# A change to a kernel

A Trainium2 kernel in raw Bass. Each change is traced through the code before it is run; then its result is given, and at the end why.

## The inputs

From the reference program:

~~~python
D_MODEL = 1024
BATCH = 1
SEQ = 1024
DEPTH = 1
DEC_BATCH = 8
DEC_SEQ = 4
PAST_LEN = 8192
PAGE_SIZE = 128
D_A = D_MODEL // 2
H_A = 4
DK = D_A // H_A
DV = D_A // H_A
D_B = D_MODEL - D_A
POOL_WINDOWS = (2, 4, 8, 16)
POOL_GROUP = D_B // len(POOL_WINDOWS)
POOL_HIST = max(POOL_WINDOWS) - 1
D_MIX = D_A + D_B
D_IN = 4 * D_A + D_B
CHUNK = 64
N_EXPERTS = 32
TOP_K = 4
D_FF = 1024
SWIGLU_LIMIT = 7.0
SWIGLU_ALPHA = 1.702
EPS = 1e-6
kernel_name = "hymba_hgrn2_pool_moe_adaln_step"
_drawn_inputs = setup_inputs
def setup_inputs(seed: int = 0) -> dict:
    key = jax.random.key(seed)
    ks = jax.random.split(key, 24)
    f32 = jnp.float32
    nrm = lambda k, shp, s: jax.random.normal(k, shp, f32) * s
    return {
        "x_prompt": nrm(ks[0], (BATCH, SEQ, D_MODEL), 1.0),
        "x_sample": nrm(ks[1], (DEC_BATCH, DEC_SEQ, D_MODEL), 1.0),
        "state_hgrn": nrm(ks[2], (DEPTH, DEC_BATCH, H_A, DK, DV), 0.5),
        "state_pool": nrm(ks[3], (DEPTH, DEC_BATCH, POOL_HIST, D_B), 1.0),
        "c_prompt": nrm(ks[4], (BATCH, D_MODEL), 1.0),
        "c_sample": nrm(ks[5], (DEC_BATCH, D_MODEL), 1.0),
        "w_ada": nrm(ks[6], (DEPTH, D_MODEL, 6 * D_MODEL), 0.5 * D_MODEL ** -0.5),
        "b_ada": nrm(ks[7], (DEPTH, 6 * D_MODEL), 0.02),
        "norm1": 1.0 + nrm(ks[8], (DEPTH, D_MODEL), 0.02),
        "norm2": 1.0 + nrm(ks[9], (DEPTH, D_MODEL), 0.02),
        "w_in": nrm(ks[10], (DEPTH, D_MODEL, D_IN), D_MODEL ** -0.5),
        "lower_bounds": nrm(ks[11], (DEPTH + 1, D_A), 0.5),
        "hgrn_norm": 1.0 + nrm(ks[12], (DEPTH, H_A, DV), 0.02),
        "w_pool": nrm(ks[13], (DEPTH, len(POOL_WINDOWS), POOL_GROUP, POOL_GROUP), POOL_GROUP ** -0.5),
        "pool_scale": 1.0 + nrm(ks[14], (DEPTH, D_B), 0.1),
        "w_out": nrm(ks[15], (DEPTH, D_MIX, D_MODEL), D_MIX ** -0.5),
        "w_router": nrm(ks[16], (DEPTH, D_MODEL, N_EXPERTS), D_MODEL ** -0.5),
        "b_router": nrm(ks[17], (DEPTH, N_EXPERTS), 0.01),
        "w_gu": nrm(ks[18], (DEPTH, N_EXPERTS, D_MODEL, 2 * D_FF), D_MODEL ** -0.5),
        "b_gu": nrm(ks[19], (DEPTH, N_EXPERTS, 2 * D_FF), 0.02),
        "w_down": nrm(ks[20], (DEPTH, N_EXPERTS, D_FF, D_MODEL), D_FF ** -0.5),
        "b_down": nrm(ks[21], (DEPTH, N_EXPERTS, D_MODEL), 0.02),
        "final_norm": 1.0 + nrm(ks[22], (D_MODEL,), 0.02),
    }
def setup_inputs(seed=0):
    import zlib
    import numpy as np
    out = dict(_drawn_inputs(seed))
    spreads = {}
    factors = {'norm1': 3.156,
     'norm2': 3.0,
     'hgrn_norm': 5.531,
     'b_router': 20.056,
     'b_gu': 8.0,
     'b_down': 42.403,
     'final_norm': 7.897}
    for name, (base, spread) in spreads.items():
        noise = np.random.default_rng([zlib.crc32(name.encode()), seed]).standard_normal(out[name].shape)
        drawn = base * np.exp(spread * noise) if base else spread * noise
        out[name] = __import__('jax').numpy.asarray(drawn.astype(out[name].dtype))
    for name, factor in factors.items():
        out[name] = (out[name] * factor).astype(out[name].dtype)
    return out
~~~

## The kernel

This version passes the check below. Parts that the changes do not touch are left out, as marked.

~~~python
from contextlib import ExitStack
import concourse.bass as bass
from concourse import mybir
F32 = mybir.dt.float32
F32R = mybir.dt.float32r
I32 = mybir.dt.int32
U32 = mybir.dt.uint32
ALU = mybir.AluOpType
ACT = mybir.ActivationFunctionType
AX = mybir.AxisListType.X
P = 128
D = 1024
KT = D // P
# ... lines 14 to 23 left out
NC = 1 + NB
# ... lines 25 to 28 left out
FF = 1024
FT = FF // P
LIMIT = 7.0
ALPHA = 1.702
EPS = 1e-6
ITEM = 256
REGION = -(-NT // ITEM) * ITEM
SLOTS = E * REGION
ITEMS = E + NT * TOPK // ITEM
# ... lines 38 to 51 left out
def modulation(nc, a, scratch):
    NP = MODS * D // 512
    BUF = 3
    s = Signals(nc, "ada")
    with ExitStack() as ctx:
        def sb(name, shape, dt=F32):
            return ctx.enter_context(nc.sbuf_tensor(name, shape, dt))
        wada = [sb(f"wada{j}", [P, KT, 512]) for j in range(BUF)]
# ... lines 60 to 62 left out
        sig = sb("sig", [NC, D])
        ident = sb("identa", [P, P])
        cT = sb("cT", [P, KT * NC])
        blank = sb("blank", [P, SLOTS // P, 2], I32)
        pt = ctx.enter_context(nc.psum_tensor("pt", [P, 512], F32))
# ... lines 68 to 71 left out
        def _(sp):
            sp.dma_start(c9[0:1, :], a["c_prompt"]).then_inc(s["c_in"], 16)
            sp.dma_start(c9[1:NC, :], a["c_sample"]).then_inc(s["c_in"], 16)
            with sp.Fori(0, NP // BUF) as i:
                for j in range(BUF):
                    sp.wait_ge(s[f"w_free{j}"], i + 1)
                    sp.wait_ge(s[f"mod_free{j}"], i + 1)
                    cols = bass.ds((i * BUF + j) * 512, 512)
                    sp.dma_start(wada[j][:, :, :], w_view[:, :, cols]).then_inc(s[f"w_in{j}"], 16)
                    sp.dma_start(bada[j][:, :], a["b_ada"][0:1, cols].broadcast_to([NC, 512])).then_inc(s[f"b_in{j}"], 16)
# ... lines 82 to 93 left out
        def _(pe):
            for j in range(BUF):
                pe.sem_inc(s[f"w_free{j}"], 1)
            pe.wait_ge(s["ident"], 1)
            pe.wait_ge(s["c_silu"], 1)
            for k in range(KT):
                last = pe.transpose(pt[:, k * NC:(k + 1) * NC], sig[:, k * P:(k + 1) * P], ident[0:NC, 0:NC])
            last.then_inc(s["cT_ps"], 1)
            pe.wait_ge(s["cT"], 1)
            with pe.Fori(0, NP // BUF) as i:
                for j in range(BUF):
                    pe.wait_ge(s[f"w_in{j}"], i * 16 + 16)
                    pe.wait_ge(s[f"mod_free{j}"], i + 1)
                    for k in range(KT):
                        last = pe.matmul(pm[j][0:NC, :], cT[:, k * NC:(k + 1) * NC], wada[j][:, k, :],
                                         start=(k == 0), stop=(k == KT - 1))
                    last.then_inc(s[f"w_free{j}"], 1)
        @block.scalar
        def _(act):
            act.wait_ge(s["c_in"], 32)
            act.activation(sig[:, :], c9[:, :], ACT.Sigmoid).then_inc(s["c_sig"], 1)
# ... lines 115 to 121 left out
        def _(dve):
            for j in range(BUF):
                dve.sem_inc(s[f"mod_free{j}"], 1)
                dve.sem_inc(s[f"mod_out{j}"], 16)
            dve.wait_ge(s["c_sig"], 1)
            dve.tensor_tensor(sig[:, :], sig[:, :], c9[:, :], ALU.mult).then_inc(s["c_silu"], 1)
            dve.wait_ge(s["cT_ps"], 1)
            dve.tensor_copy(cT[:, :], pt[:, 0:KT * NC]).then_inc(s["cT"], 1)
            with dve.Fori(0, NP // BUF) as i:
                for j in range(BUF):
# ... lines 132 to 134 left out
                    dve.tensor_tensor(modt[j][:, :], pm[j][0:NC, :], bada[j][:, :], ALU.add).then_inc(s[f"mod{j}"], 1)
                    dve.engine_nop().then_inc(s[f"mod_free{j}"], 1)
    s.clear()
def mixing(nc, a, scratch, out, keep):
    s = Signals(nc, "mix")
    with ExitStack() as ctx:
        def sb(name, shape, dt=F32):
            return ctx.enter_context(nc.sbuf_tensor(name, shape, dt))
        probs, pdense = keep["probs"], keep["pdense"]
        ident = keep["ident"]
        w_in = sb("w_in", [P, KT, D_IN])
        w_out = sb("w_out", [P, KT, D])
        w_pool = sb("w_pool", [P, H, P])
        w_rt = sb("w_rt", [P, KT, E])
# ... lines 149 to 152 left out
        cols = sb("cols", [P, 3 * H])
# ... lines 154 to 170 left out
        hT = sb("hT", [P, KT * P])
# ... lines 172 to 183 left out
        mixT = sb("mixT", [P, KT * P])
# ... lines 185 to 206 left out
        pA, pB, pQ, pF, pV, pI, pG, pW = (ctx.enter_context(nc.psum_tensor(n, [P, 512], F32))
# ... lines 208 to 272 left out
        def pe_tile(pe, t, T, G, blocks, sample):
            done = t + 1
            pe.wait_ge(s["h1"], done)
            for kt in range(KT):
                bank = (pA, pB)[kt // 4]
                last = pe.transpose(bank[:, (kt % 4) * T:(kt % 4 + 1) * T], h[0:T, kt * P:(kt + 1) * P], ident[0:T, 0:T])
# ... lines 279 to 281 left out
            for bank, first, name in ((pF, HW, "f_mm"), (pQ, 0, "q_mm"), (pV, 4 * HW, "v_mm")):
                for m in range(H):
                    for kt in range(KT):
                        last = pe.matmul(bank[:, m * T:(m + 1) * T], w_in[:, kt, first + m * P:first + (m + 1) * P],
                                         hT[:, kt * T:(kt + 1) * T], start=(kt == 0), stop=(kt == KT - 1))
                last.then_inc(s[name], 1)
            for bank, first, name in ((pI, 2 * HW, "i_mm"), (pG, 3 * HW, "g_mm")):
                for kt in range(KT):
                    last = pe.matmul(bank[0:T, :], hT[:, kt * T:(kt + 1) * T], w_in[:, kt, first:first + HW],
                                     start=(kt == 0), stop=(kt == KT - 1))
# ... lines 292 to 309 left out
            for i in range(len(blocks)):
# ... lines 311 to 313 left out
                xl = lev[i % 2]
                for m in range(H):
                    last = pe.matmul(lvl_ps[(i + 1) % 2][0:T, m * T:(m + 1) * T], xl[:, m * T:(m + 1) * T],
                                     xl[:, m * T:(m + 1) * T], start=True, stop=True)
# ... lines 318 to 340 left out
            else:
# ... lines 342 to 352 left out
                for j in range(NB):
                    bank = (pG, pF)[j % 2]
                    if j >= 2:
                        pe.wait_ge(s["S_s"], H * (j - 1))
                    for m in range(H):
                        last = pe.matmul(bank[:, m * P:(m + 1) * P], kT[0:T, m * P:(m + 1) * P], Vz[:, j, m * P:(m + 1) * P], start=True, stop=True)
# ... lines 359 to 365 left out
            for n, bank in enumerate((pW, pQ)):
                for kt in range(KT):
                    last = pe.matmul(bank[0:T, :], mixT[:, kt * T:(kt + 1) * T], w_out[:, kt, n * 512:(n + 1) * 512],
                                     start=(kt == 0), stop=(kt == KT - 1))
                last.then_inc(s["out_mm"], 1)
            pe.wait_ge(s["h2"], done)
            for kt in range(KT):
                bank = (pA, pB)[kt // 4]
                last = pe.transpose(bank[:, (kt % 4) * T:(kt % 4 + 1) * T], h[0:T, kt * P:(kt + 1) * P], ident[0:T, 0:T])
# ... lines 375 to 377 left out
            for kt in range(KT):
                last = pe.matmul(pI[0:T, 0:E], hT[:, kt * T:(kt + 1) * T], w_rt[:, kt, :], start=(kt == 0), stop=(kt == KT - 1))
# ... lines 380 to 385 left out
        def _(pe):
# ... lines 387 to 389 left out
            pe.wait_ge(s["cols"], 1)
# ... lines 391 to 399 left out
        def act_norm(act, src, T, col, done, tag):
# ... lines 401 to 403 left out
            act.activation(rs[0:T, col:col + 1], ss[0:T, col:col + 1], ACT.Ln, scale=1.0 / D, bias=eps[0:T, :]).then_inc(s["ln" + tag], 1)
            act.wait_ge(s["ln" + tag], done)
            act.activation(rs[0:T, col:col + 1], rs[0:T, col:col + 1], ACT.Exp, scale=-0.5).then_inc(s["r" + tag], 1)
        def act_tile(act, t, T, G, blocks, sample):
# ... lines 408 to 412 left out
            act.activation(hT[:, 0:4 * T], pA[:, 0:4 * T], ACT.Copy).then_inc(s["hT_lo"], 1)
            act.wait_ge(s["f_mm"], done)
            act.activation(sgf[:, 0:n], pF[:, 0:n], ACT.Sigmoid).then_inc(s["sgf"], 1)
            act.wait_ge(s["q_mm"], done)
            act.activation(sgq[:, 0:n], pQ[:, 0:n], ACT.Sigmoid).then_inc(s["sgq"], 1)
            act.wait_ge(s["v_mm"], done)
            if not sample:
                act.wait_ge(s["carried"], done)
                act.activation(vx[:, :, HIST:HIST + T], pV[:, 0:n].rearrange("p (h t) -> p h t", h=H), ACT.Copy).then_inc(s["vx"], 1)
            act.wait_ge(s["i_mm"], done)
            act.activation(v[0:T, :], pI[0:T, :], ACT.Copy).then_inc(s["v"], 1)
            act.wait_ge(s["g_mm"], done)
            act.activation(gs[0:T, :], pG[0:T, :], ACT.Sigmoid).then_inc(s["sgg"], 1)
            if sample:
                act.activation(vtc, pV[:, 0:n], ACT.Copy).then_inc(s["vtc"], 1)
                act.activation(vxs[:, :, :, HIST:HIST + TS], pV[:, 0:n].rearrange("p (h b t) -> p h b t", h=H, b=NB), ACT.Copy)
                act.wait_ge(s["hist_ps"], 1)
                act.activation(vxs[:, :, :, 0:HIST], pB[:, 0:H * NB * HIST].rearrange("p (h b t) -> p h b t", h=H, b=NB), ACT.Copy).then_inc(s["vx"], 1)
                act.wait_ge(s["vrow_s_ps"], 1)
                act.activation(junk[0:NS, 0:HW], pA[0:NS, :], ACT.Copy).then_inc(s["vrow_s"], 1)
# ... lines 433 to 447 left out
            act.activation(kT[0:T, :], pW[0:T, :], ACT.Copy).then_inc(s["kT"], 1)
# ... lines 449 to 454 left out
            act.activation(rs[0:T, 2:2 + H], ss[0:T, 2:2 + H], ACT.Ln, scale=1.0 / P, bias=eps[0:T, :]).then_inc(s["lno"], 1)
            act.wait_ge(s["lno"], done)
            act.activation(rs[0:T, 2:2 + H], rs[0:T, 2:2 + H], ACT.Exp, scale=-0.5).then_inc(s["ro"], 1)
            act.wait_ge(s["oT_ps"], done)
            act.activation(mixT[:, 0:n], pA[:, 0:n], ACT.Copy).then_inc(s["oT"], 1)
# ... lines 460 to 462 left out
            act.activation(hT[:, 0:4 * T], pA[:, 0:4 * T], ACT.Copy).then_inc(s["h2T_lo"], 1)
            act.wait_ge(s["nmax"], done)
            act.activation(sm[0:T, 1:5], top[0:T, 0:TOPK], ACT.Exp, bias=sm[0:T, 0:1], accum_out=sm[0:T, 5:6]).then_inc(s["etop"], 1)
        @block.scalar
        def _(act):
            act.wait_ge(s["lbd"], 1)
            act.activation(lb[:, :], lbd[:, :], ACT.Sigmoid).then_inc(s["lb"], 1)
# ... lines 470 to 473 left out
            act.activation(junk[:, 0:HW], pB[:, :], ACT.Copy).then_inc(s["vrow"], 1)
# ... lines 475 to 481 left out
        def dve_tile(dve, t, T, G, blocks, sample):
# ... lines 483 to 489 left out
            dve.tensor_tensor(h[0:T, :], h[0:T, :], add1[0:T, :], ALU.add).then_inc(s["h1"], 1)
# ... lines 491 to 493 left out
            for m in range(H):
                last = dve.tensor_scalar(f[:, m * T:(m + 1) * T], sgf[:, m * T:(m + 1) * T], oml[:, m:m + 1], lb[:, m:m + 1], ALU.mult, ALU.add)
# ... lines 496 to 500 left out
            dve.tensor_tensor_scan(b[:, 0:n], rmask[:, 0:n], lf[:, 0:n], 0.0, ALU.mult, ALU.add).then_inc(s["b"], 1)
            dve.wait_ge(s["b"], done)
            bg = b[:, 0:n].rearrange("p (g c) -> p g c", c=G)
            dve.tensor_tensor(dk[:, 0:n].rearrange("p (g c) -> p g c", c=G), bg[:, :, G - 1:G].broadcast_to([P, n // G, G]), bg, ALU.subtract).then_inc(s["dk"], 1)
# ... lines 505 to 507 left out
            def take(i):
# ... lines 509 to 511 left out
                dve.sem_inc(s["met"], 1)
# ... lines 513 to 516 left out
            for i, B in enumerate(blocks):
# ... lines 518 to 521 left out
                dve.tensor_tensor(dl, border.broadcast_to(list(left.shape)), left, ALU.subtract)
                dve.tensor_tensor(dr, right, border.broadcast_to(list(left.shape)), ALU.subtract).then_inc(s["dlev"], 1)
# ... lines 524 to 529 left out
            if not sample:
                dve.wait_ge(s["S_mm"], done)
                for m in range(H):
                    last = dve.scalar_tensor_tensor(out=S[:, m * P:(m + 1) * P], in0=S[:, m * P:(m + 1) * P], scalar=eb[:, (m + 1) * T - 1:(m + 1) * T],
                                                    in1=pG[:, m * P:(m + 1) * P], op0=ALU.mult, op1=ALU.add)
# ... lines 535 to 542 left out
            for m in range(H):
                last = dve.tensor_scalar(mixT[:, n + m * T:n + (m + 1) * T], pV[:, m * T:(m + 1) * T], cols[:, 2 * H + m:2 * H + m + 1], None, ALU.mult)
            last.then_inc(s["pool_y"], 1)
            if sample:
                for j in range(NB):
                    dve.wait_ge(s["S_s_mm"], j + 1)
                    bank = (pG, pF)[j % 2]
                    for m in range(H):
                        c = m * NS + j * TS + TS - 1
                        dve.scalar_tensor_tensor(out=S0[:, j, m, :], in0=S0[:, j, m, :], scalar=eb[:, c:c + 1],
                                                 in1=bank[:, m * P:(m + 1) * P], op0=ALU.mult, op1=ALU.add).then_inc(s["S_s"], 1)
            for j, bank in enumerate((pW, pQ)):
                dve.wait_ge(s["out_mm"], 2 * t + j + 1)
                last = dve.tensor_tensor(h[0:T, j * 512:(j + 1) * 512], bank[0:T, :], gate1[0:T, j * 512:(j + 1) * 512], ALU.mult)
            last.then_inc(s["gated"], 1)
            dve.wait_ge(s["gated"], done)
            dve.tensor_tensor(x[0:T, :], x[0:T, :], h[0:T, :], ALU.add).then_inc(s["x1"], 1)
# ... lines 560 to 562 left out
            dve.tensor_tensor(h[0:T, :], h[0:T, :], add2[0:T, :], ALU.add).then_inc(s["h2"], 1)
# ... lines 564 to 566 left out
            dve.tensor_tensor(lg[0:T, :], pI[0:T, 0:E], b_rt[0:T, :], ALU.add).then_inc(s["lg"], 1)
            dve.wait_ge(s["lg"], done)
            dve.sem_inc(s["met"], 1)
# ... lines 570 to 588 left out
            dve.tensor_reduce(chosen[0:T, :], hot[0:T, :].rearrange("p (c e) -> p e c", c=TOPK), AX, ALU.add).then_inc(s["chosen"], 1)
            pd = pdense[0:T, bass.ds(t, 1), :] if not isinstance(t, int) else pdense[0:T, t:t + 1, :]
            dve.tensor_reduce(pos[0:T, :], hotp[0:T, :].rearrange("p (c e) -> p e c", c=TOPK), AX, ALU.add).then_inc(s["pd"], 1)
# ... lines 592 to 595 left out
            dve.tensor_tensor(pos[0:T, :], pV[0:T, 0:E], slot0[0:T, :], ALU.add).then_inc(s["pos"], 1)
# ... lines 597 to 599 left out
            dve.tensor_tensor(slot0[:, :], slot0[:, :], pV[:, E:2 * E], ALU.add).then_inc(s["rank_used"], 1)
            dve.wait_ge(s["hotpos"], done)
            dve.tensor_reduce(slotf[0:T, :], hot[0:T, :].rearrange("p (c e) -> p c e", c=TOPK), AX, ALU.add).then_inc(s["slotf"], 1)
# ... lines 603 to 608 left out
        def _(dve):
            dve.sem_inc(s["h2_out"], 16)
            dve.sem_inc(s["slotc_free"], 1)
# ... lines 612 to 617 left out
            dve.tensor_copy(cols[:, :], pA[:, 0:3 * H]).then_inc(s["cols"], 1)
            dve.wait_ge(s["cols"], 1)
            dve.tensor_tensor(lbd[:, :], cols[:, 0:H], cols[:, H:2 * H], ALU.subtract).then_inc(s["lbd"], 1)
            dve.wait_ge(s["lb"], 1)
            dve.tensor_scalar(oml[:, :], lb[:, :], -1.0, 1.0, ALU.mult, ALU.add)
            dve.wait_ge(s["rows_in"], 16 * 9)
            dve.scalar_tensor_tensor(out=mul1[:, :], in0=mul1[:, :], scalar=1.0, in1=x[:, :], op0=ALU.add, op1=ALU.mult)
            dve.scalar_tensor_tensor(out=mul2[:, :], in0=mul2[:, :], scalar=1.0, in1=h[:, :], op0=ALU.add, op1=ALU.mult).then_inc(s["x_free"], 1)
            dve.wait_ge(s["x_free"], 1)
            dve.wait_ge(s["consts"], 1)
            with dve.Fori(0, TILES) as t:
                dve_tile(dve, t, P, P, BLOCKS, False)
                dve.wait_ge(s["x1_out"], t * 16 + 16)
                dve.sem_inc(s["x_free"], 1)
            dve.wait_ge(s["rows_s"], 16 * (2 + 5 * NB))
            dve.scalar_tensor_tensor(out=mul1[0:NS, :], in0=mul1[0:NS, :], scalar=1.0, in1=x[0:NS, :], op0=ALU.add, op1=ALU.mult)
            dve.scalar_tensor_tensor(out=mul2[0:NS, :], in0=mul2[0:NS, :], scalar=1.0, in1=h[0:NS, :], op0=ALU.add, op1=ALU.mult).then_inc(s["rows_s_set"], 1)
# ... lines 635 to 641 left out
            dve.tensor_tensor(cnt[:, :], slot0[:, :], region0[:, :], ALU.subtract).then_inc(s["im0"], 1)
# ... lines 643 to 645 left out
            for c in range(1, REGION // ITEM):
                dve.tensor_scalar(im["t"][:, :], cnt[:, :], float(c * ITEM), None, ALU.is_gt).then_inc(s["im0"], 1)
                step += 1
                dve.wait_ge(s["im0"], step)
                dve.tensor_tensor(im["m"][:, :], im["m"][:, :], im["t"][:, :], ALU.add).then_inc(s["im0"], 1)
                step += 1
                dve.wait_ge(s["im0"], step)
            dve.tensor_tensor_scan(im["cum"][:, :], ones[:, 0:E], im["m"][:, :], 0.0, ALU.mult, ALU.add).then_inc(s["im1"], 1)
# ... lines 654 to 656 left out
            dve.tensor_reduce(ic[0:M, 0:1], im["le"][0:M, :], AX, ALU.add)
            dve.tensor_tensor(im["lem"][0:M, :], im["le"][0:M, :], im["m"][0:M, :], ALU.mult).then_inc(s["im1"], 1)
            dve.wait_ge(s["im1"], 3)
            dve.tensor_reduce(ic[0:M, 1:2], im["lem"][0:M, :], AX, ALU.add)
            dve.tensor_scalar(im["hot"][0:M, :], iota_e[0:M, :], ic[0:M, 0:1], None, ALU.is_equal).then_inc(s["im1"], 1)
            dve.wait_ge(s["im1"], 4)
            dve.tensor_tensor(ic[0:M, 2:3], iota_p[0:M, 0:1], ic[0:M, 1:2], ALU.subtract)
            dve.tensor_tensor(im["hot"][0:M, :], im["hot"][0:M, :], cnt[0:M, :], ALU.mult).then_inc(s["im1"], 1)
            dve.wait_ge(s["im1"], 5)
            dve.tensor_reduce(ic[0:M, 3:4], im["hot"][0:M, :], AX, ALU.add)
            dve.tensor_scalar(ic[0:M, 4:5], ic[0:M, 2:3], float(ITEM), None, ALU.mult).then_inc(s["im1"], 1)
            dve.wait_ge(s["im1"], 6)
            dve.tensor_tensor(ic[0:M, 5:6], ic[0:M, 3:4], ic[0:M, 4:5], ALU.subtract).then_inc(s["im1"], 1)
            dve.wait_ge(s["im1"], 7)
            dve.scalar_tensor_tensor(out=ic[0:M, 6:7], in0=ic[0:M, 0:1], scalar=float(REGION), in1=ic[0:M, 4:5], op0=ALU.mult, op1=ALU.add)
# ... lines 672 to 674 left out
            for size in SIZES[1:-1]:
                dve.wait_ge(s["im1"], step)
                dve.tensor_tensor(ic[0:M, 7:8], ic[0:M, 7:8], ic[0:M, 8:9], ALU.add).then_inc(s["im1"], 1)
# ... lines 678 to 681 left out
            dve.tensor_tensor(ic[0:M, 7:8], ic[0:M, 7:8], ic[0:M, 8:9], ALU.add).then_inc(s["im1"], 1)
# ... lines 683 to 685 left out
            dve.tensor_scalar(tab_f[:, 2:3], ic[0:M, 6:7], float(SLOTS - ITEM), None, ALU.min).then_inc(s["items"], 1)
        def pool_tile(pool, t, T, G, blocks, sample):
# ... lines 688 to 690 left out
            pool.sem_inc(s["met"], 1)
            pool.tensor_scalar(k[:, 0:n], f[:, 0:n], -1.0, 1.0, ALU.mult, ALU.add).then_inc(s["k"], 1)
# ... lines 693 to 699 left out
            for i, B in enumerate(blocks):
# ... lines 701 to 713 left out
            for g, w in enumerate(WINDOWS):
# ... lines 715 to 720 left out
                pool.tensor_tensor(dst, c[:, :, :, sh:width], c[:, :, :, 0:nw], ALU.add).then_inc(s["win"], 1)
# ... lines 722 to 727 left out
            pool.tensor_tensor(pw1[:, 0:n].rearrange("p (h b t) -> p h b t", h=H, b=nb), wd[:, 0:n].rearrange("p (h b t) -> p h b t", h=H, b=nb),
                               src[:, :, :, HIST:HIST + tt], ALU.subtract).then_inc(s["pool_d"], 1)
            if not sample:
                pool.wait_ge(s["pool_d"], done)
                pool.sem_inc(s["met"], 1)
                for g, w in enumerate(WINDOWS):
# ... lines 734 to 738 left out
            if sample:
# ... lines 740 to 748 left out
                for j in range(NB):
                    last = pool.tensor_scalar(Vz[:, j, :], v[0:NS, :], seqmask[:, j:j + 1], 0.0, ALU.mult, ALU.add)
                last.then_inc(s["Vz"], 1)
            pool.wait_ge(s["slotc"], done)
            pool.sem_inc(s["met"], 1)
# ... lines 754 to 757 left out
            pool.sem_inc(s["slotc_free"], 1)
        @block.gpsimd
        def _(pool):
# ... lines 761 to 798 left out
            pool.iota(ramp[:, :], [[1, P]], base=1, channel_multiplier=0).then_inc(s["c0"], 1)
            pool.memset(vx[:, :, :], 0.0).then_inc(s["c0"], 1)
            pool.wait_ge(s["c0"], 6)
            pool.tensor_copy(iota_e[:, :], iota_i[:, :])
            pool.tensor_copy(iota_p[:, :], iota_pi[:, :])
            pool.tensor_copy(wd[:, 0:P], ramp[:, :]).then_inc(s["c0"], 1)
            pool.wait_ge(s["c0"], 7)
            pool.tensor_scalar(slot0[:, :], iota_e[:, :], float(REGION), 0.0, ALU.mult, ALU.add)
            pool.tensor_scalar(region0[:, :], iota_e[:, :], float(REGION), 0.0, ALU.mult, ALU.add)
            for g, w in enumerate(WINDOWS):
                last = pool.tensor_scalar(icnt[:, g, :], wd[:, 0:P], float(w), 1.0, ALU.min, ALU.mult)
            last.then_inc(s["cnt"], 1)
            pool.wait_ge(s["icnt_r"], 1)
            pool.engine_nop().then_inc(s["consts"], 1)
            pool.sem_inc(s["carried"], 1)
            with pool.Fori(0, TILES) as t:
                pool_tile(pool, t, P, P, BLOCKS, False)
                pool.tensor_copy(vx[:, :, 0:HIST], vx[:, :, P:P + HIST]).then_inc(s["carried"], 1)
            pool_tile(pool, TILES, NS, TS, BLOCKS_S, True)
            pool.wait_ge(s["listed"], 64 * (TILES + 1))
    s.clear()
def experts(nc, a, scratch):
    s = Signals(nc, "moe")
# ... lines 822 to 827 stand in the diff
        def ps(name):
            return ctx.enter_context(nc.psum_tensor(name, [P, 512], F32))
        raw = [sb(f"raw{j}", [P, 2, KT, 256]) for j in range(RAW)]
        hi = [sb(f"hi{j}", [P, 2, KT, P], F32R) for j in range(SPLIT)]
        lo = [sb(f"lo{j}", [P, 2, KT, P], F32R) for j in range(SPLIT)]
        table = sb("table", [1, (ITEMS + 1) * 3], I32)
        identm = sb("identm", [P, P])
# ... lines 835 to 851 stand in the diff
        bgu_view = a["b_gu"][0].rearrange("e (j p) -> e j p", p=P)
        def field(eng, i, c, top):
            return eng.value_load(table[0:1, bass.ds(i * 3 + c, 1)], min_val=0, max_val=top)
        def per_class(eng, body):
            with eng.Fori(0, ITEMS) as i:
                cls = field(eng, i, 0, IDLE)
                for v, n in enumerate(SIZES):
                    with eng.If(cls == v):
                        body(i, n)
        def raw_unit(k):
            piece = raw[k // 2 % RAW]
            if k < GU:
                return piece[:, :, :, k % 2 * P:(k % 2 + 1) * P]
            return piece[:, k % 2, :, :].rearrange("p k (u n) -> p u k n", u=2)
        @block.sync
        def _(sp):
            sp.dma_start(table[:, :], scratch["table"].rearrange("i c -> (i c)").unsqueeze(0)).then_inc(s["table"], 16)
            sp.wait_ge(s["table"], 16)
            def load(e, q):
                for u in range(2):
                    src = (gu_view[bass.ds(e, 1), u, :, :, q * 256:(q + 1) * 256] if q < GU // 2
                           else dn_view[bass.ds(e, 1), 2 * q - GU + u])
                    sp.dma_start(raw[q % RAW][:, u, :, :], src.rearrange("o p k n -> (o p) k n")).then_inc(s[f"raw{q % RAW}"], 16)
            def load_bias(e):
                sp.dma_start(brow[:, :], bgu_view[bass.ds(e, 1)].rearrange("o j p -> (o j) p")).then_inc(s["brow"], 16)
# ... lines 877 to 880 left out
            with sp.Fori(0, ITEMS) as i:
                cls = field(sp, i, 0, IDLE)
                with sp.If(cls < IDLE):
                    e = field(sp, i, 1, E - 1)
                    e_next = field(sp, i + 1, 1, E - 1)
                    for q in range(RAW, PIECES + RAW):
                        sp.wait_ge(s["lo"], i * UNITS + 2 * (q - RAW) + 2)
                        load(e if q < PIECES else e_next, q % PIECES)
                        if q == RAW:
                            sp.wait_ge(s["bcol_ps"], i + 1)
                            load_bias(e_next)
                    with sp.If(field(sp, i + 1, 0, IDLE) == IDLE):
                        for j in range(RAW):
                            sp.wait_ge(s[f"raw{j}"], i * 64 + 96)
                        sp.sem_inc(s["met"], 1)
        @block.gpsimd
        def _(pool):
            pool.memset(identm[:, :], 0.0).then_inc(s["ident0"], 1)
            pool.wait_ge(s["ident0"], 1)
            pool.affine_select(out=identm[:, :], in_=identm[:, :], compare_op=ALU.not_equal, fill=1.0,
                               base=0, pattern=[[-1, P]], channel_multiplier=1).then_inc(s["ident"], 1)
            def gather(item):
                first = field(pool, item, 2, SLOTS - ITEM)
                for m in range(2):
                    pool.dma_start(idx[:, m, :], scratch["slots"][bass.ds(first + m * P, P), :]).then_inc(s["idx"], 16)
                pool.wait_ge(s["idx"], item * 32 + 32)
                pool.sem_inc(s["met"], 1)
                for m in range(2):
                    pool.indirect_dma_start(xg[m][:, :], None, scratch["h2"][:, :],
                                            bass.IndirectOffsetOnAxis(ap=idx[:, m, 0:1], axis=0)).then_inc(s["xg"], 16)
            def item(i, n):
                pool.wait_ge(s["x_ps"], i * 4 + 4)
                pool.sem_inc(s["met"], 1)
                pool.tensor_copy(dest[:, :], idx[:, :, 1]).then_inc(s["dest"], 1)
                pool.wait_ge(s["dest"], i + 1)
# ... lines 916 to 929 stand in the diff
                        pool.indirect_dma_start(scratch["y"][:, :], bass.IndirectOffsetOnAxis(ap=dest[0:rows, m:m + 1], axis=0),
                                                y[m][0:rows, :], None, bounds_check=NT * TOPK - 1, oob_is_err=False)\
                            .then_inc(s["y_out"], 32 if n <= P else 16)
                pool.wait_ge(s["y_out"], i * 32 + 32)
                pool.sem_inc(s["y_free"], 1)
            pool.wait_ge(s["table"], 16)
            gather(0)
            pool.sem_inc(s["y_free"], 1)
            pool.sem_inc(s["alo"], 2)
            per_class(pool, item)
        @block.tensor
        def _(pe):
            def transpose_rows(item, g):
# ... lines 943 to 975 stand in the diff
                for k in range(UNITS):
                    if k == 0:
                        pe.wait_ge(s["xlo"], i * 4 + 4)
                    if k == GU:
                        transpose_rows(i + 1, 0)
# ... lines 981 to 990 stand in the diff
                        transpose_rows(i + 1, 3)
                    if k == GU + 1:
                        transpose_bias(i + 1)
                    if k == GU + 2:
                        transpose_y(i, n, 0)
                transpose_y(i, n, 1)
            pe.wait_ge(s["ident"], 1)
# ... lines 998 to 1008 stand in the diff
                kk = k % UNITS
                q = kk // 2
                act.wait_ge(s[f"raw{q % RAW}"], (i + k // UNITS) * 64 + q // RAW * 32 + 32)
                if k >= AHEAD:
                    act.wait_ge(s["unit_mm"], i * UNITS + k - AHEAD + 1)
                act.activation(hi[kk % SPLIT][:, :, :, :], raw_unit(kk), ACT.Copy).then_inc(s["hi"], 1)
# ... lines 1015 to 1052 stand in the diff
            for k in range(AHEAD):
                split_hi(0, k)
            act.wait_ge(s["bcol"], 1)
            per_class(act, item)
        @block.vector
        def _(dve):
            def split_lo(i, k):
                kk = k % UNITS
                dve.wait_ge(s["hi"], i * UNITS + k + 1)
                dve.tensor_tensor(lo[kk % SPLIT][:, :, :, :], raw_unit(kk), hi[kk % SPLIT][:, :, :, :].bitcast(F32), ALU.subtract).then_inc(s["lo"], 1)
# ... lines 1063 to 1077 stand in the diff
                dve.scalar_tensor_tensor(out=act1[j % 2][:, 0:n], in0=up[j % 2][:, 0:n], scalar=1.0, in1=glu[j % 2][:, 0:n],
                                         op0=ALU.add, op1=ALU.mult).then_inc(s["act"], 1)
            def y_out(i, n, half):
                dve.wait_ge(s["y_ps"], 2 * i + half + 1)
# ... lines 1082 to 1090 stand in the diff
                    if k == GU:
# ... lines 1092 to 1100 stand in the diff
                    if 1 <= k < GU:
                        finish(i, n, k - 1)
                    if k == GU + 2:
                        bias_cols(i + 1)
# ... lines 1105 to 1110 stand in the diff
            for k in range(AHEAD):
                split_lo(0, k)
            bias_cols(0)
            per_class(dve, item)
    s.clear()
def combination(nc, a, scratch, out, keep):
    with ExitStack() as ctx:
        def sb(name, shape, dt=F32):
            return ctx.enter_context(nc.sbuf_tensor(name, shape, dt))
        def two(name, shape, dt=F32):
            return [sb(f"{name}{j}", shape, dt) for j in range(2)]
        s = Signals(nc, "cmb")
        probs, pdense, ident = keep["probs"], keep["pdense"], keep["ident"]
        gate2, gate2_s, fnorm = sb("gate2", [P, D]), sb("gate2_s", [NS, D]), sb("fnorm", [P, D])
        bdown = sb("bdown", [E, D])
        eps = sb("epsc", [P, 1])
        pr, pd, pT = two("pr", [P, TOPK]), two("pd", [P, E]), two("pT", [E, P])
        yk = two("yk", [P, TOPK, D])
        x1, acc, res, sq = two("x1c", [P, D]), two("acc", [P, D]), two("res", [P, D]), sb("sq", [P, D])
        ss, r = two("ssc", [P, 1]), two("rc", [P, 1])
        ppT = [ctx.enter_context(nc.psum_tensor(f"ppT{j}", [P, 512], F32)) for j in range(2)]
        pb = [[ctx.enter_context(nc.psum_tensor(f"pb{j}{c}", [P, 512], F32)) for c in range(2)] for j in range(2)]
        block = ctx.enter_context(nc.Block())
        PAIRS = TILES // 2
# ... lines 1135 to 1156 left out
        def _(pool):
            for u in range(2):
                pool.sem_inc(s[f"sum{u}"], 1)
            def tile(i, u, T, t, sample):
# ... lines 1161 to 1166 left out
                pool.tensor_tensor(acc[u][0:T, :], acc[u][0:T, :], x1[u][0:T, :], ALU.add).then_inc(s[f"sum{u}"], 1)
            all_tiles(pool, tile)
        @block.tensor
        def _(pe):
            pe.wait_ge(s["rows"], 16 * (NB + 3))
            def tile(i, u, T, t, sample):
# ... lines 1173 to 1175 left out
                for c in range(2):
                    last = pe.matmul(pb[u][c][0:T, :], pT[u][:, 0:T], bdown[:, c * 512:(c + 1) * 512], start=True, stop=True)
                last.then_inc(s[f"bias{u}"], 1)
            all_tiles(pe, tile)
        @block.scalar
        def _(act):
            for u in range(2):
                act.sem_inc(s[f"out{u}"], 16)
            def tile(i, u, T, t, sample):
                act.wait_ge(s[f"pT_ps{u}"], i + 1)
                act.activation(pT[u][:, 0:T], ppT[u][0:E, 0:T], ACT.Copy).then_inc(s[f"pT{u}"], 1)
# ... lines 1187 to 1190 left out
                act.activation(r[u][0:T, :], ss[u][0:T, :], ACT.Ln, scale=1.0 / D, bias=eps[0:T, :]).then_inc(s[f"ln{u}"], 1)
                act.wait_ge(s[f"ln{u}"], i + 1)
                act.activation(r[u][0:T, :], r[u][0:T, :], ACT.Exp, scale=-0.5).then_inc(s[f"r{u}"], 1)
# ... lines 1194 to 1200 left out
        def _(dve):
            dve.memset(eps[:, :], EPS).then_inc(s["epsc"], 1)
            dve.wait_ge(s["rows"], 16 * (NB + 3))
            def tile(i, u, T, t, sample):
# ... lines 1205 to 1207 left out
                dve.wait_ge(s[f"bias{u}"], i + 1)
                dve.wait_ge(s[f"yk{u}"], i * 16 + 16)
                for c in range(2):
                    last = dve.scalar_tensor_tensor(out=acc[u][0:T, c * 512:(c + 1) * 512], in0=yk[u][0:T, 0, c * 512:(c + 1) * 512], scalar=pr[u][0:T, 0:1],
                                                    in1=pb[u][c][0:T, :], op0=ALU.mult, op1=ALU.add)
                last.then_inc(s[f"part{u}"], 1)
                for c in range(1, TOPK):
                    dve.wait_ge(s[f"part{u}"], i * (TOPK - 1) + c)
                    last = dve.scalar_tensor_tensor(out=acc[u][0:T, :], in0=yk[u][0:T, c, :], scalar=pr[u][0:T, c:c + 1],
                                                    in1=acc[u][0:T, :], op0=ALU.mult, op1=ALU.add)
                    last.then_inc(s[f"part{u}" if c < TOPK - 1 else f"weighed{u}"], 1)
# ... lines 1219 to 1223 left out
def build(nc, a, out):
# ... lines 1225 to 1234 left out
    with ExitStack() as ctx:
        keep = {
            "probs": ctx.enter_context(nc.sbuf_tensor("probs", [P, TILES + 1, TOPK], F32)),
            "pdense": ctx.enter_context(nc.sbuf_tensor("pdense", [P, TILES + 1, E], F32)),
            "ident": ctx.enter_context(nc.sbuf_tensor("ident", [P, P], F32)),
# ... lines 1240 to 1261 left out
~~~

## The check

Each version is built for the chip and then run in the instruction-level simulator with its race detector on. The run must end, and the outputs must be finite and agree with the reference within bounds. A version can fail by a data race, a semaphore race, a deadlock, NaN or inf, wrong values, a read of memory that it has not written, or a refusal by the build. The simulator fills memory that was never written with NaN and refuses most reads of bytes that still belong to an earlier tile.

## Change 1, to the kernel above

~~~diff
--- before.py
+++ after.py
@@ -822,6 +822,7 @@
     UNITS, GU = FT + 4, FT
     PIECES, RAW = UNITS // 2, 3
     SPLIT, AHEAD, BANKS = 4, 3, 3
+    FIRST = 0
     with ExitStack() as ctx:
         def sb(name, shape, dt=F32):
             return ctx.enter_context(nc.sbuf_tensor(name, shape, dt))
@@ -835,17 +836,16 @@
         idx = sb("idx", [P, 2, 2], I32)
         dest = sb("dest", [P, 2], I32)
         xg = [sb(f"xg{m}", [P, D]) for m in range(2)]
-        xhi, xlo = sb("xhi", [P, KT, ITEM], F32R), sb("xlo", [P, KT, ITEM], F32R)
+        xs = sb("xs", [P, KT, 2, ITEM], F32R)
         brow = sb("brow", [2 * FT, P])
         bcol = sb("bcol", [P, 2 * FT])
+        low = [[sb(f"low{j}{u}", [P, ITEM]) for u in range(2)] for j in range(2)]
         gate, sig, up, glu, act1 = ([sb(f"{n}{j}", [P, ITEM]) for j in range(2)] for n in ("gatem", "sigm", "upm", "glum", "actm"))
-        ahi, alo = sb("ahi", [P, FT, ITEM], F32R), sb("alo", [P, FT, ITEM], F32R)
+        acts = sb("acts", [P, FT, 2, ITEM], F32R)
         yT = sb("yT", [P, KT, ITEM])
         y = [sb(f"y{m}", [P, D]) for m in range(2)]
-        px = [ps("px0"), ps("px1")]
-        pz = [ps(f"pz{j}") for j in range(BANKS)]
-        py = [ps("py0"), ps("py1")]
-        pb = ps("pbias")
+        pt = [ps("pt0"), ps("pt1")]
+        pz = [[ps(f"pz{j}{u}").rearrange("p (h n) -> p h n", h=2) for u in range(2)] for j in range(BANKS)]
         block = ctx.enter_context(nc.Block())
         gu_view = a["w_gu"][0].rearrange("e (k p) (u n) -> e u p k n", p=P, u=2)
         dn_view = a["w_down"][0].rearrange("e (k p) (q n) -> e q p k n", p=P, n=256)
@@ -916,14 +916,18 @@
                 gather(i + 1)
                 for j in range(GU + 1):
                     if j < GU:
+                        c = j % 2
+                        pool.wait_ge(s["read"], i * UNITS + j + 1 + BANKS)
+                        pool.sem_inc(s["met"], 1)
+                        pool.tensor_scalar(up[c][:, 0:n], up[c][:, 0:n], -LIMIT, LIMIT, ALU.max, ALU.min).then_inc(s["clip"], 1)
                         pool.wait_ge(s["sig"], i * GU + j + 1)
-                        pool.tensor_tensor(glu[j % 2][:, 0:n], gate[j % 2][:, 0:n], sig[j % 2][:, 0:n], ALU.mult).then_inc(s["glu"], 1)
+                        pool.tensor_tensor(glu[c][:, 0:n], gate[c][:, 0:n], sig[c][:, 0:n], ALU.mult).then_inc(s["glu"], 1)
                     if j:
                         c = j - 1
                         pool.wait_ge(s["ahi"], i * GU + c + 1)
-                        pool.tensor_tensor(alo[:, c, 0:n], act1[c % 2][:, 0:n], ahi[:, c, 0:n].bitcast(F32), ALU.subtract).then_inc(s["alo"], 1)
-                pool.wait_ge(s["y0"], 2 * i + 2)
-                pool.wait_ge(s["y1"], 2 * i + 2)
+                        pool.tensor_tensor(acts[:, c, 1, 0:n], act1[c % 2][:, 0:n], acts[:, c, 0, 0:n].bitcast(F32), ALU.subtract).then_inc(s["alo"], 1)
+                pool.wait_ge(s["y0"], 2 * i + 3)
+                pool.wait_ge(s["y1"], 2 * i + 3)
                 pool.sem_inc(s["met"], 1)
                 for m, rows in enumerate((min(P, n), n - P)):
                     if rows > 0:
@@ -943,33 +947,34 @@
                 m, half = g // 2, g % 2
                 if g == 0:
                     pe.wait_ge(s["xg"], item * 32 + 32)
-                else:
+                    if item is not FIRST:
+                        pe.wait_ge(s["y0"], 2 * item - 1)
+                        pe.wait_ge(s["y1"], 2 * item - 1)
+                elif g > 1:
                     pe.wait_ge(s["xlo"], item * 4 + g - 1)
                 for c in range(4):
-                    last = pe.transpose(px[half][:, c * P:(c + 1) * P], xg[m][:, (half * 4 + c) * P:(half * 4 + c + 1) * P], identm[:, :])
+                    last = pe.transpose(pt[half][:, c * P:(c + 1) * P], xg[m][:, (half * 4 + c) * P:(half * 4 + c + 1) * P], identm[:, :])
                 last.then_inc(s["x_ps"], 1)
             def transpose_bias(item):
                 pe.wait_ge(s["brow"], item * 16 + 16)
+                pe.wait_ge(s["xlo"], item * 4 + 3)
                 pe.sem_inc(s["met"], 1)
-                pe.transpose(pb[:, 0:2 * FT], brow[:, :], identm[0:2 * FT, 0:2 * FT]).then_inc(s["bcol_ps"], 1)
-            def products(bank, cols, n, k, u, xh, xl, alo=None):
-                out = bank[:, cols:cols + n]
-                for kt in range(KT):
-                    if alo is not None and kt == KT - 1:
-                        pe.wait_ge(s["alo"], alo)
-                    wh, wl = hi[k % SPLIT][:, u, kt, :], lo[k % SPLIT][:, u, kt, :]
-                    pe.matmul(out, wh, xh[:, kt, 0:n], start=(kt == 0), stop=False)
-                    pe.matmul(out, wh, xl[:, kt, 0:n], start=False, stop=False)
-                    last = pe.matmul(out, wl, xh[:, kt, 0:n], start=False, stop=(kt == KT - 1))
-                return last
+                pe.transpose(pt[0][:, 0:2 * FT], brow[:, :], identm[0:2 * FT, 0:2 * FT]).then_inc(s["bcol_ps"], 1)
+            def product(k, u, kt, moving, n):
+                bank, wh, wl = pz[k % BANKS][u], hi[k % SPLIT][:, u, kt, :], lo[k % SPLIT][:, u, kt, :]
+                both = lambda: pe.matmul(bank[:, :, 0:n], wh, moving[:, kt, :, 0:n], start=(kt == 0), stop=(kt == KT - 1))
+                if kt == 0:
+                    both()
+                last = pe.matmul(bank[:, 0, 0:n], wl, moving[:, kt, 0, 0:n], start=False, stop=False)
+                return both() if kt else last
             def transpose_y(i, n, half):
-                pe.wait_ge(s["act_read"], i * UNITS + GU + 2 * half + 2 + BANKS)
-                pe.wait_ge(s["y0"], 2 * i + half) if half else None
-                pe.wait_ge(s["y1"], 2 * i + half) if half else None
+                pe.wait_ge(s["read"], i * UNITS + GU + 2 * half + 2 + BANKS)
+                pe.wait_ge(s["y0"], 2 * i + 2) if half else pe.wait_ge(s["bcol"], i + 2)
+                pe.wait_ge(s["y1"], 2 * i + 2) if half else pe.wait_ge(s["xlo"], i * 4 + 8)
                 for m, rows in enumerate((min(P, n), n - P)):
                     if rows > 0:
                         for c in range(4):
-                            bank, at = (py[m], c * P) if n > P else (py[c // 2], c % 2 * P)
+                            bank, at = (pt[m], c * P) if n > P else (pt[c // 2], c % 2 * P)
                             last = pe.transpose(bank[0:rows, at:at + P], yT[:, half * 4 + c, m * P:m * P + rows], identm[:, :])
                 last.then_inc(s["y_ps"], 1)
             def item(i, n):
@@ -981,10 +986,16 @@
                         transpose_rows(i + 1, 1)
                         pe.wait_ge(s["alo"], i * GU + GU + 1)
                     pe.wait_ge(s["lo"], i * UNITS + k + 1)
-                    pe.wait_ge(s["act_read"], i * UNITS + k + 1)
-                    xh, xl = (xhi, xlo) if k < GU else (ahi, alo)
-                    for u in range(2):
-                        last = products(pz[k % BANKS], u * 256, n, k, u, xh, xl, i * GU + GU + 2 if (k, u) == (GU, 0) else None)
+                    pe.wait_ge(s["read"], i * UNITS + k + 1)
+                    moving = xs if k < GU else acts
+                    if k == GU:
+                        steps = [(u, kt) for u in range(2) for kt in range(KT - 1)] + [(0, KT - 1), (1, KT - 1)]
+                    else:
+                        steps = [(u, kt) for u in range(2) for kt in range(KT)]
+                    for at, (u, kt) in enumerate(steps):
+                        if k == GU and at == 2 * KT - 2:
+                            pe.wait_ge(s["alo"], i * GU + GU + 2)
+                        last = product(k, u, kt, moving, n)
                     last.then_inc(s["unit_mm"], 1)
                     if k == GU:
                         transpose_rows(i + 1, 2)
@@ -998,11 +1009,9 @@
             pe.wait_ge(s["table"], 16)
             pe.sem_inc(s["unit_mm"], 1)
             for g in range(4):
-                transpose_rows(0, g)
-            transpose_bias(0)
+                transpose_rows(FIRST, g)
+            transpose_bias(FIRST)
             per_class(pe, item)
-        def unit_halves(bank, n):
-            return bank[:, :].rearrange("p (u n) -> p u n", u=2)[:, :, 0:n]
         @block.scalar
         def _(act):
             def split_hi(i, k):
@@ -1015,38 +1024,42 @@
             def rows_hi(item, g):
                 m, half = g // 2, g % 2
                 act.wait_ge(s["x_ps"], item * 4 + g + 1)
-                act.activation(xhi[:, half * 4:half * 4 + 4, m * P:(m + 1) * P], px[half][:, :].rearrange("p (k t) -> p k t", k=4), ACT.Copy).then_inc(s["xhi"], 1)
+                act.activation(xs[:, half * 4:half * 4 + 4, 0, m * P:(m + 1) * P], pt[half][:, :].rearrange("p (k t) -> p k t", k=4), ACT.Copy).then_inc(s["xhi"], 1)
             def act_hi(i, n, j):
                 act.wait_ge(s["act"], i * GU + j + 1)
-                act.activation(ahi[:, j, 0:n], act1[j % 2][:, 0:n], ACT.Copy).then_inc(s["ahi"], 1)
+                act.activation(acts[:, j, 0, 0:n], act1[j % 2][:, 0:n], ACT.Copy).then_inc(s["ahi"], 1)
             def y_out(i, n, half):
                 act.wait_ge(s["y_ps"], 2 * i + half + 1)
                 if half == 0:
                     act.wait_ge(s["y_free"], i + 1)
                 w = 512 if n > P else 256
-                act.activation(y[0][0:min(P, n), half * 512:half * 512 + w], py[0][0:min(P, n), 0:w], ACT.Copy).then_inc(s["y0"], 1)
+                act.activation(y[0][0:min(P, n), half * 512:half * 512 + w], pt[0][0:min(P, n), 0:w], ACT.Copy).then_inc(s["y0"], 1)
             def item(i, n):
                 for k in range(UNITS):
                     split_hi(i, k + AHEAD)
+                    act.wait_ge(s["unit_mm"], i * UNITS + k + 2)
+                    act.wait_ge(s["read"], i * UNITS + k - 1 + BANKS)
+                    for u in range(2):
+                        part, to = pz[k % BANKS][u][:, 1, 0:n], low[k % 2][u][:, 0:n]
+                        if k < GU:
+                            act.activation(to, part, ACT.Identity, bias=bcol[:, u * FT + k:u * FT + k + 1]).then_inc(s[f"low{u}"], 1)
+                        else:
+                            act.activation(to, part, ACT.Copy).then_inc(s[f"low{u}"], 1)
+                    if k < GU:
+                        act.wait_ge(s["gate"], i * GU + k + 1)
+                        act.activation(sig[k % 2][:, 0:n], gate[k % 2][:, 0:n], ACT.Sigmoid, scale=ALPHA).then_inc(s["sig"], 1)
                     if 1 <= k <= GU:
                         act_hi(i, n, k - 1)
                     if k == GU:
                         rows_hi(i + 1, 0)
                         rows_hi(i + 1, 1)
-                    act.wait_ge(s["unit_mm"], i * UNITS + k + 2)
-                    if k < GU:
-                        act.wait_ge(s["dve_read"], i * GU + k + 1)
-                        act.activation(sig[k % 2][:, 0:n], gate[k % 2][:, 0:n], ACT.Sigmoid, scale=ALPHA).then_inc(s["sig"], 1)
-                        act.activation(up[k % 2][:, 0:n], pz[k % BANKS][:, 256:256 + n], ACT.Identity, bias=bcol[:, FT + k:FT + k + 1]).then_inc(s["act_read"], 1)
-                    else:
-                        act.activation(yT[:, 2 * (k - GU):2 * (k - GU) + 2, 0:n], unit_halves(pz[k % BANKS], n), ACT.Copy).then_inc(s["act_read"], 1)
                     if k == GU + 1:
                         rows_hi(i + 1, 2)
                         rows_hi(i + 1, 3)
                     if k == UNITS - 1:
                         y_out(i, n, 0)
                 y_out(i, n, 1)
-            act.sem_inc(s["act_read"], BANKS)
+            act.sem_inc(s["y0"], 1)
             act.wait_ge(s["table"], 16)
             for g in range(4):
                 rows_hi(0, g)
@@ -1063,15 +1076,14 @@
             def rows_lo(item, g):
                 m, half = g // 2, g % 2
                 dve.wait_ge(s["xhi"], item * 4 + g + 1)
-                at = (slice(None), slice(half * 4, half * 4 + 4), slice(m * P, (m + 1) * P))
-                dve.tensor_tensor(xlo[at], px[half][:, :].rearrange("p (k t) -> p k t", k=4), xhi[at].bitcast(F32), ALU.subtract).then_inc(s["xlo"], 1)
+                def part(h):
+                    return xs[:, half * 4:half * 4 + 4, h, m * P:(m + 1) * P]
+                dve.tensor_tensor(part(1), pt[half][:, :].rearrange("p (k t) -> p k t", k=4), part(0).bitcast(F32), ALU.subtract).then_inc(s["xlo"], 1)
             def bias_cols(item):
                 dve.wait_ge(s["bcol_ps"], item + 1)
-                dve.tensor_copy(bcol[:, :], pb[:, 0:2 * FT]).then_inc(s["bcol"], 1)
+                dve.tensor_copy(bcol[:, :], pt[0][:, 0:2 * FT]).then_inc(s["bcol"], 1)
                 dve.wait_ge(s["bcol"], item + 1)
             def finish(i, n, j):
-                dve.wait_ge(s["act_read"], i * UNITS + j + 1 + BANKS)
-                dve.tensor_scalar(up[j % 2][:, 0:n], up[j % 2][:, 0:n], -LIMIT, LIMIT, ALU.max, ALU.min).then_inc(s["clip"], 1)
                 dve.wait_ge(s["clip"], i * GU + j + 1)
                 dve.wait_ge(s["glu"], i * GU + j + 1)
                 dve.wait_ge(s["alo"], i * GU + j + 1)
@@ -1082,9 +1094,9 @@
                 if half == 0:
                     dve.wait_ge(s["y_free"], i + 1)
                 if n > P:
-                    dve.tensor_copy(y[1][0:n - P, half * 512:(half + 1) * 512], py[1][0:n - P, :]).then_inc(s["y1"], 1)
+                    dve.tensor_copy(y[1][0:n - P, half * 512:(half + 1) * 512], pt[1][0:n - P, :]).then_inc(s["y1"], 1)
                 else:
-                    dve.tensor_copy(y[0][0:n, half * 512 + 256:(half + 1) * 512], py[1][0:n, 0:256]).then_inc(s["y1"], 1)
+                    dve.tensor_copy(y[0][0:n, half * 512 + 256:(half + 1) * 512], pt[1][0:n, 0:256]).then_inc(s["y1"], 1)
             def item(i, n):
                 for k in range(UNITS):
                     split_lo(i, k + AHEAD)
@@ -1092,9 +1104,17 @@
                         finish(i, n, GU - 1)
                         rows_lo(i + 1, 0)
                         rows_lo(i + 1, 1)
-                    if k < GU:
-                        dve.wait_ge(s["unit_mm"], i * UNITS + k + 2)
-                        dve.tensor_scalar(gate[k % 2][:, 0:n], pz[k % BANKS][:, 0:n], bcol[:, k:k + 1], LIMIT, ALU.add, ALU.min).then_inc(s["dve_read"], 1)
+                    dve.wait_ge(s["unit_mm"], i * UNITS + k + 2)
+                    first, second = pz[k % BANKS]
+                    c = k % 2
+                    gu = k < GU
+                    dve.wait_ge(s["low0"], i * UNITS + k + 1)
+                    dve.tensor_tensor(gate[c][:, 0:n] if gu else yT[:, 2 * (k - GU), 0:n], first[:, 0, 0:n], low[c][0][:, 0:n], ALU.add).then_inc(s["add0"], 1)
+                    dve.wait_ge(s["low1"], i * UNITS + k + 1)
+                    dve.tensor_tensor(up[c][:, 0:n] if gu else yT[:, 2 * (k - GU) + 1, 0:n], second[:, 0, 0:n], low[c][1][:, 0:n], ALU.add).then_inc(s["read"], 1)
+                    if gu:
+                        dve.wait_ge(s["add0"], i * UNITS + k + 1)
+                        dve.tensor_scalar(gate[c][:, 0:n], gate[c][:, 0:n], LIMIT, None, ALU.min).then_inc(s["gate"], 1)
                     if k == GU + 1:
                         rows_lo(i + 1, 2)
                         rows_lo(i + 1, 3)
@@ -1105,6 +1125,8 @@
                     if k == UNITS - 1:
                         y_out(i, n, 0)
                 y_out(i, n, 1)
+            dve.sem_inc(s["read"], BANKS)
+            dve.sem_inc(s["y1"], 1)
             dve.wait_ge(s["table"], 16)
             for g in range(4):
                 rows_lo(0, g)
~~~

### Trace

1. The hunks in order.
 - Constants: `FIRST = 0` is added as a Python integer.
 - Buffers: `xhi`/`xlo` merge into `xs`, and `ahi`/`alo` into `acts`. `low` is new, four [128, 256] tiles. PSUM becomes `pt[0..1]` plus `pz[j][u]`, 3 x 2 banks.
 - GpSimd: it takes over the `up` clip, reads the `acts` halves, and its `y0`/`y1` waits become `2 * i + 3`.
 - PE helpers: `transpose_rows`, `transpose_bias` and `transpose_y` now share `pt`. `product` replaces `products`.
 - PE `item`: `act_read` becomes `read`. Unit GU walks `steps`, with the last two after an `alo` wait.
 - ScalarE: the `unit_mm` wait, the `low` copies and the sigmoid now stand above `act_hi`. `y0` is pre-incremented by 1.
 - VectorE: it adds the high PSUM half to `low`, increments `add0`, `read` and `gate`, and pre-increments `read` by 3 and `y1` by 1.

2. Do the banks and bytes fit? There are 6 `pz` and 2 `pt` banks, eight of 2 KiB, which is all of PSUM. `xs` holds 8 * 2 * 256 * 4 = 16 KiB, as `xhi` and `xlo` together did, and `acts` likewise. `low` adds 4 KiB. With raw 48, hi and lo 64, xg 8, xs 16, acts 16, yT 8, y 8, the ten activation tiles 10 and low 4, the large tiles come to 182 KiB, and the small ones add a few KiB. The Trainium skill's SBUF page gives about 208 KiB usable, so space is not the failure.

3. Is accumulation in `product` sound? At kt = 0, `both()` runs with `start=True` over `bank[:, :, 0:n]`, at most 512 columns. The low-weight product then adds into half 0 with `start=False`. The two u groups sit in different banks, so interleaving them in `steps` clears nobody's bits: the Trainium skill's PSUM page limits a first matmul's clear to the bank containing its output. At kt = 7 the `wl` product precedes `both()`, so `last` is the final write. For GU, `steps` has 14 + 2 entries, and `at == 2 * KT - 2` is 14, the first kt = 7 step.

4. Do ScalarE and VectorE collide on a `pz` bank, since both read the same one? ScalarE reads half 1 and increments `low0` or `low1`. VectorE's reads of half 0 follow `wait_ge(s["low0"], i * UNITS + k + 1)` and the `low1` wait. PE reuses the bank for unit k + 3 after `read` reaches i*12 + k + 4, which with the initial 3 means unit k was added. Closed by those waits.

5. Can `low[k % 2]` be overwritten early? ScalarE waits `read >= i*12 + k - 1 + 3`, so k - 1 units of this item have been added. Unit k - 2, the tile's previous user, is the last of these. For k = 0 of a later item the count reaches back across the item boundary in the same way.

6. Is `pt` reused safely in the prologue? Groups 0 and 1 fill `pt[0]` and `pt[1]`. Group 2 waits `xlo >= 1`, group 3 waits `xlo >= 2`, and the bias transpose waits `xlo >= 3`, by which time group 2 has been read out of `pt[0]`. `FIRST` is the same object the test `item is not FIRST` compares, so the prologue skips the `y0`/`y1` waits. For item 1, group 0 needs `y0 >= 1` and `y1 >= 1`, which the two pre-increments meet.

7. First trip, i = 0, k = 0. `unit_mm` starts at 1 from `pe.sem_inc(s["unit_mm"], 1)`. PE unit 0 needs `read >= 1`, and 3 is already there. It completes and `unit_mm` becomes 2. ScalarE passes its wait for 0 + 0 + 2 = 2, writes `low`, and waits `gate >= 1`. VectorE passes both `low` waits, adds, and takes the minimum after `add0`, so `gate` becomes 1. The sigmoid follows, and GpSimd clips after `read >= 4`.

8. Middle trip, k = 4. ScalarE waits `unit_mm >= 6`, copies, waits `gate >= 5`, then runs `act_hi(3)`, which waits `act >= 4`. VectorE issues `finish(3)` after its k = 4 adds. That needs `clip`, `glu` and `alo >= 4`. The initial 2 plus indices 0 and 1 give 4, so it proceeds. PE units 0 to 7 read `xs` only, so none of them depends on `acts`.

9. Last gate-up to down transition, k = GU = 8, i = 0: does the moved `unit_mm` wait still permit `act_hi(7)`? `acts[:, 7, ...]` is written by `act_hi(i, n, 7)`, called only under `if 1 <= k <= GU: act_hi(i, n, k - 1)`, that is at k = 8. In the new order ScalarE first executes `act.wait_ge(s["unit_mm"], i * UNITS + k + 2)`, which is `unit_mm >= 10`. With the initial 1, this asks for nine finished units, including unit 8.

10. What does unit 8 need? Its moving operand is `acts`, kt 0 to 7. Before the last two steps PE executes `pe.wait_ge(s["alo"], i * GU + GU + 2)`, that is `alo >= 10`. GpSimd gave 2 in advance and adds 1 per index, so all eight indices are needed. Index 7 is at j = 8, behind `pool.wait_ge(s["ahi"], i * GU + c + 1)`, that is `ahi >= 8`. The eighth `ahi` comes only from `act_hi(7)`.

11. Could anything else release this ring? `unit_mm` rises only through the one starting increment and `last.then_inc(s["unit_mm"], 1)` after step 16 of the unit, so it stands at 9. `ahi` stands at 7 and `alo` at 9. The earlier wait in `split_hi(0, 11)` asks for `unit_mm >= 9` and passes, so ScalarE does reach the blocking line. The removed text had the `unit_mm` wait after `act_hi`, where unit 8 was not awaited first. The engine's own stream is in order, so `act_hi(7)` cannot overtake the wait.

12. Remaining places, briefly. `finish(7)` on VectorE runs at the start of k = 8, before that engine's own `unit_mm` wait, so VectorE adds no second ring there. `rows_hi(i + 1, 0)` also stands after the block, but unit 8 does not use item 1's `xs`. The GpSimd clip touches SBUF only, which is legal for that engine.

13. Weighing: no race, illegal operand or missing write shows on the printed path before k = 8 of the first item. There ScalarE waits for unit 8, PE for `alo` of index 7, GpSimd for `ahi` of index 7, and that sits behind ScalarE's wait. The ring depends on no timing and is met on every schedule by the first item that is not idle. The forecast is a deadlock.

Verdict before the run: it deadlocks (chance of passing: 3 in 100).

### Result

The version deadlocked.

~~~text
DeadlockException: Deadlock detected!
simulate(): machine quiescent with 15 timeline(s) still parked — deadlock:
  Core 0: ACT waits for PE, PE waits for PL, PL waits for ACT.
  The program has branches, so an instruction said to be still to come may never run.
  Core 0: ACT is stuck at I-7907 (EventSemaphore, just before kernel.py:1047): moe_unit_mm (Sem124) is 9 and must be >= 10. PE I-3540 (Matmult, kernel.py:965) adds 1 on each pass of its loop, and PE is stuck in that loop at I-3854; 95 more instructions would add to it.
  Core 0: PE is stuck at I-3854 (Matmult, kernel.py:968): moe_alo (Sem113) is 9 and must be >= 10. PL I-2203 (TensorTensor, kernel.py:928) adds 1 on each pass of its loop, and PL is stuck in that loop at I-2271; 63 more instructions would add to it.
  Core 0: PL is stuck at I-2271 (TensorTensor, ke
~~~

## Trying a fix

Steps 9 to 11 found it. The message's `moe_unit_mm` 9 of 10 (ACT), `moe_alo` 9 of 10 (PE) and ACT -> PE -> PL ring match; its Pool line is cut. At k = GU, `act_hi` must precede the `unit_mm` wait; for smaller k it must stay, since `finish(k - 1)` follows VectorE's `low0` wait.

~~~diff
--- before.py
+++ after.py
@@ -1038,4 +1038,6 @@
                 for k in range(UNITS):
                     split_hi(i, k + AHEAD)
+                    if k == GU:
+                        act_hi(i, n, k - 1)
                     act.wait_ge(s["unit_mm"], i * UNITS + k + 2)
                     act.wait_ge(s["read"], i * UNITS + k - 1 + BANKS)
@@ -1049,5 +1051,5 @@
                         act.wait_ge(s["gate"], i * GU + k + 1)
                         act.activation(sig[k % 2][:, 0:n], gate[k % 2][:, 0:n], ACT.Sigmoid, scale=ALPHA).then_inc(s["sig"], 1)
-                    if 1 <= k <= GU:
+                    if 1 <= k < GU:
                         act_hi(i, n, k - 1)
                     if k == GU:
~~~

`finish(7)` stands before VectorE's waits on `xhi` and on unit 8, so `act_hi(7)` gets its `act`, GpSimd then supplies the tenth `alo`, and unit 8 ends. The `ahi` count stays eight per item and no space is added. `rows_hi` may stay behind unit 8, which does not need it. The down units and the `pt` hand-overs now run for the first time; their counts recount soundly, so a hidden fault is the smaller chance. Chance of passing: 80 in 100.

The patched version passed the check.

The pass confirms the ring was the fault, and none behind it shows in the simulator; the patched version was not run on a chip. The patch cures it. It gives up no part of the change: unit 8 needs `act_hi(7)` anyway. The two hunks ran only together. The forecast says "the `pt` hand-overs now run for the first time"; the prologue's had already run, and inside `item` PE had issued `transpose_rows(i + 1, 0)` and `transpose_rows(i + 1, 1)` for item 0 before it stalled. It had also issued the first 14 of unit 8's 16 steps, since it was stuck at the `alo` wait for 10. The rest of unit 8, the later down units and the later `pt` hand-overs were new.

## Why change 1 failed

The rule comes from the code: a wait must not precede, on its own engine, the increment its release depends on. The kernel before the change had `act_hi` above ScalarE's `unit_mm` wait, and that order protected these lines. ScalarE's queue is strict FIFO per the Trainium skill, so a chip would hang too (not run).

The trace in hindsight. The forecast was right: steps 9 to 11 decided it and hold. The `ahi` value of 7 follows from the code. No deciding step rested on left-out lines. Step 1 has a slip that decides nothing: GpSimd does not read both `acts` halves, but reads half 0 and writes half 1. The result settles that the run reaches item 0's unit 8, as steps 7 and 8 held. The patched version's pass agrees with steps 3 to 6 in the simulator, and with step 12, which named no second fault.

To carry over. When a wait for unit k's products is moved above other work on the same engine, check whether unit k itself consumes that work, above all at the phase change, where the first unit of the new phase needs the last piece of the old one.
